# A change to a kernel

A Trainium2 kernel in Tile. Each change is traced through the code before it is run; then its result is given, and at the end why.

## The inputs

From the reference program:

~~~python
D_MODEL = 1024
BATCH = 1
SEQ = 1024
DEPTH = 1
D_CONV = 512
CONV_K = 3
N_HEADS = 8
HEAD_DIM = 64
D_ATTN = N_HEADS * HEAD_DIM
N_IDX_HEADS = 8
IDX_DIM = 64
TOPK_MAX = 256
Q_BLOCK = 128
N_BUCKETS = 32
MAX_EXACT = 16
MAX_DISTANCE = 128
D_FF = -(-8 * D_MODEL // (3 * 256)) * 256
EPS = 1e-6
PROJ_SIZES = (
    D_CONV, D_CONV, D_CONV,
    D_ATTN, HEAD_DIM, HEAD_DIM,
    N_IDX_HEADS * IDX_DIM, IDX_DIM,
    N_IDX_HEADS,
    D_MODEL, D_MODEL,
)
N_PROJ = int(sum(PROJ_SIZES))
PROJ_SPLITS = [int(v) for v in np.cumsum(PROJ_SIZES)[:-1]]
DEPTH_2 = 2
N_A = DEPTH_2 // 2
N_B = DEPTH_2 - N_A
EXPAND = 2
A_WIDTH = EXPAND * D_MODEL
POOL_WINDOWS = (2, 4, 8, 16)
N_POOL_GROUPS = len(POOL_WINDOWS)
GROUP_WIDTH = A_WIDTH // N_POOL_GROUPS
N_HEADS_2 = D_MODEL // HEAD_DIM
N_KV_HEADS = max(1, N_HEADS_2 // 8)
GQA_GROUPS = N_HEADS_2 // N_KV_HEADS
B_WIDTH = N_HEADS_2 * HEAD_DIM
WINDOW = 128
BLOCK = 128
NEG_INF = -1e30
_drawn_inputs = setup_inputs
def setup_inputs(seed=0):
    out = dict(first_inputs(seed))
    for name, value in second_inputs(seed + 1).items():
        if name != "x":
            out[name + "_2"] = value
    return out
def setup_inputs(seed=0):
    import zlib
    import numpy as np
    out = dict(_drawn_inputs(seed))
    spreads = {}
    factors = {'b_gate': 8.0,
     'g_ffn': 4.18,
     'g_final': 2.687,
     'norm_g_2': 4.14,
     'ada_b_2': 3.817,
     'a_scale_2': 3.036,
     'kv_norm_g_2': 8.0,
     'kv_ada_b_2': 8.0,
     'b_sinks_2': 37.023,
     'rel_bias_2': 3.197}
    for name, (base, spread) in spreads.items():
        noise = np.random.default_rng([zlib.crc32(name.encode()), seed]).standard_normal(out[name].shape)
        drawn = base * np.exp(spread * noise) if base else spread * noise
        out[name] = __import__('jax').numpy.asarray(drawn.astype(out[name].dtype))
    for name, factor in factors.items():
        out[name] = (out[name] * factor).astype(out[name].dtype)
    return out
~~~

## The kernel

This version passes the check below. Parts that the changes do not touch are left out, as marked.

~~~python
import contextlib
import math
import numpy as np
import concourse.bacc as bacc
import concourse.bass as bass
import concourse.tile as tile
from concourse import mybir
from concourse.bass_utils import run_bass_kernel_spmd
F32 = mybir.dt.float32
F32R = mybir.dt.float32r
I32 = mybir.dt.int32
I16 = mybir.dt.int16
U16 = mybir.dt.uint16
AF = mybir.ActivationFunctionType
OP = mybir.AluOpType
PSUM = bass.MemoryType.PSUM
DRAM = bass.MemoryType.DRAM
T = 1024
D = 1024
KD = 8
NB = 8
P = 128
BIG = 1.0e30
HUGE = 3.0e38
EPS = 1.0e-6
NFF = 22
POOL_W = (2, 4, 8, 16)
WB = 4
LOAD_AHEAD = 5
SPLIT_AHEAD = 3
NU = 45
DSA_ORDER = [7, 6, 5, 4, 3, 2, 1, 0]
IDX_RATE = 8
WARM = 30
WARM_LOADS = 3
PV_LAG = 2
RATE = 0.75
CREDIT = 5000.0
SMALLS = 4
SQ, SP, SO, SD = 2, 2, 1, 3
CARRY = 0.0
PAIR_LAG = 4500.0
NORM_LAG = 2500.0
ADA_PACE = 2500.0
FFN_RATE = 0.88
FFN_LOADS = 6
VEC = {}
_o = 0
for _n, _w in (
    ("g_mix", 8), ("b_gate", 16), ("conv_w", 12), ("g_ffn", 8), ("g_final", 8),
    ("norm_g", 16), ("ada_b", 64), ("a_scale", 16), ("kv_norm_g", 8), ("final_g", 8),
    ("sinks", 16),
):
    VEC[_n] = (_o, _o + _w)
    _o += _w
NVEC = _o
NCST = 128 + 128 + 4 * 16
IN_CHUNKS = (
    [("iq", i) for i in range(4)] + [("ikk", 0), ("viw", 0)]
    + [(n, j) for j in range(4) for n in ("cc", "cx", "cb")]
    + [("ga", m) for m in range(8)] + [("gb", m) for m in range(8)]
    + [("q", i) for i in range(4)]
)
QUARTERS = ("a11", "a12", "a11", "s1", "a21", "a12", "a22")
class HL:
    def __init__(self, h, l):
        self.h = h
        self.l = l
    def __getitem__(self, idx):
        return HL(self.h[idx], self.l[idx])
class Quartered:
    def __init__(self, em):
        self.em = em
        self.part = {}
        self.raw = {}
        self.sums = [None] * 4
    def add(self, half):
        em = self.em
        for q in range(2):
            self.raw[q, half] = [em.u("hn") for _ in range(2)]
            t = [em.act("h") for _ in range(2)]
            self.part[q, half] = [t[j // 2][:, hs(j % 2)] for j in range(4)]
    def value(self, m, half):
        return self.raw[m // 4, half][m % 4 // 2][:, hs(m % 2)]
    def park(self, q, half):
        em = self.em
        self.parked = em.dp.tile([2, P, T], F32, name="parked")
        for j in range(2):
            em.nc.gpsimd.dma_start(out=self.parked[j], in_=self.raw[q, half][j])
    def restore(self, q, half):
        em = self.em
        self.part[q, half] = []
        for j in range(2):
            n = em.u("hn")
            em.nc.gpsimd.dma_start(out=n, in_=self.parked[j])
            t = em.act("h")
            em.split(t, n)
            self.part[q, half] += [t[:, hs(0)], t[:, hs(1)]]
    def __getitem__(self, m):
        return Tokens(self, m)
    def combine(self):
# ... lines 102 to 109 left out
        for i, a in ((1, (1, 1)), (2, (0, 1)), (0, (0, 0)), (3, (1, 0))):
# ... lines 111 to 113 left out
            for j in range(2):
                t = em.act("hs")
                em.split(t, r[a][j])
                em.flush(1)
                out += [t[:, hs(0)], t[:, hs(1)]]
                yield
            self.sums[i] = out
            del r[a]
class Tokens:
    def __init__(self, act, m):
        self.act = act
        self.m = m
    def __getitem__(self, s):
        return self.act.part[self.m // 4, s[1].start // 512][self.m % 4]
def f32(ap):
    return ap.bitcast(F32)
def hs(half):
    return slice(half * 512, half * 512 + 512)
class Weights:
    def __init__(self, em, plan):
        self.em = em
        self.plan = plan
        self.raw = {}
        self.done = {}
        self.pair = {}
        self.slots = []
        self.loads = LOAD_AHEAD
        self.pos = 0
        self.nraw = 0
        self.nsplit = 0
        self.reach = SPLIT_AHEAD
    def _load(self, i):
        key, ap, n = self.plan[i]
        if key[0] == "st":
            self.pair.setdefault(key[1], {}).update({a: self._quarter(b) for a, b in ap.items()})
            return
        t = self.em.wraw.tile([P, WB, P], F32, tag="wraw", name=f"wraw{i}")
        o = t[:, :n, :]
        if len(ap.shape) == 4:
            o = o.rearrange("p (m k) n -> p m k n", m=ap.shape[1])
        self.em.nc.sync.dma_start(out=o, in_=ap)
        self.raw[i] = t
    def _quarter(self, ap):
        t = self.slots.pop(0)
        self.em.nc.sync.dma_start(out=t.rearrange("p (k n) -> p k n", n=P), in_=ap)
        return t
    def _combine(self, f, i):
        gp = self.em.nc.gpsimd
        t = self.pair[f]
        t["ready"] = t.get("ready", 0) + 1
        if i == 2:
            s = self.em.wraw.tile([P, WB, P], F32, tag="wraw", name=f"sum{f}")
            t["s1"] = s.rearrange("p k n -> p (k n)")
            gp.tensor_tensor(t["s1"], t["a21"], t["a22"], op=OP.add)
            gp.tensor_tensor(t["a21"], t["a11"], t["a21"], op=OP.subtract)
        if t["ready"] == 3:
            gp.tensor_tensor(t["a11"], t["s1"], t["a11"], op=OP.subtract)
            gp.tensor_tensor(t["a12"], t["a12"], t["a11"], op=OP.subtract)
    def _split(self, i):
# ... lines 173 to 180 left out
        h = em.wspl.tile([P, WB, P], F32R, tag="wh", name=f"wh{i}")
        l = em.wspl.tile([P, WB, P], F32R, tag="wl", name=f"wl{i}")
# ... lines 183 to 192 left out
    def load_one(self):
        self._load(self.nraw)
        self.nraw += 1
    def _room(self, i):
        key, ap, n = self.plan[i]
        return key[0] != "st" or len(ap) <= len(self.slots)
# ... lines 199 to 213 left out
    def get(self, key):
        i = self.pos
        assert self.plan[i][0] == key, (self.plan[i][0], key)
        self.pos += 1
        self.ahead()
        w = self.done.pop(i)
        return w[:, : self.plan[i][2], :]
class Tally:
    def __init__(self, engine):
        self.engine = engine
        self.ns = 0.0
    def __getattr__(self, name):
        fn = getattr(self.engine, name)
        def call(out, *args, **kw):
            fast = out.dtype == I16 or name in ("tensor_copy", "tensor_scalar") and "accum_out" not in kw
            self.ns += 60 + (0.53 if fast else 1.06) * math.prod(out.shape[1:])
            return fn(out, *args, **kw)
        return call
class Emitter:
    def __init__(self, tc, A, dbg=None):
        self.tc = tc
        self.nc = tc.nc
        self.A = A
# ... lines 237 to 245 left out
    def u(self, name, dtype=F32):
        self.cnt += 1
        return self.up.tile([P, T], dtype, tag="u", name=f"{name}_{self.cnt}")
    def small(self, name, n, dtype=F32):
        self.cnt += 1
        return self.sp.tile([P, n], dtype, tag=f"s_{name}", name=f"{name}_{self.cnt}")
    def act(self, name):
        return HL(self.u(name + "h", F32R), self.u(name + "l", F32R))
    def phase(self, **tags):
        self.open.close()
        self.pools = {t: (self.open.enter_context(self.tc.tile_pool(name=f"ps_{t}_{self.cnt}", bufs=k, space=PSUM)), n)
                      for t, (n, k) in tags.items()}
    def ps(self, name, tag="ps"):
        self.cnt += 1
        pool, n = self.pools[tag]
        return pool.tile([P, 512 * n], F32, tag=tag, name=f"{name}_{self.cnt}")
    def mm(self, out, w, a, first, last):
        nc = self.nc
        nc.tensor.matmul(out, w.h, a.h, start=first, stop=False)
        nc.tensor.matmul(out, w.h, a.l, start=False, stop=False)
        nc.tensor.matmul(out, w.l, a.h, start=False, stop=last)
# ... lines 267 to 286 left out
    def chunk(self, *args):
        for _ in self.chunk_steps(*args):
            pass
    def defer(self, fn):
        self.late.append(fn)
    def flush(self, keep=0):
        while len(self.late) > keep:
            self.late.pop(0)()
    def split(self, dst, src):
        nc = self.nc
        nc.scalar.activation(dst.h, src, AF.Copy)
        self.defer(lambda: self.dve.tensor_tensor(dst.l, src, f32(dst.h), op=OP.subtract))
    def normed(self, ps, s=slice(0, T)):
        n = s.stop - s.start
        t = self.u("nd")[:, 0:n]
        if isinstance(ps, list):
            for half in range(2):
                self.dve.tensor_tensor(t[:, hs(half)], ps[half], self.rb[:, hs(half)], op=OP.mult)
        else:
            self.dve.tensor_tensor(t, ps[:, 0:n], self.rb[:, s], op=OP.mult)
        return t
    def split_heads(self, dst, src, scale=1.0):
        nc = self.nc
        e, o = slice(0, 64), slice(64, 128)
        nc.scalar.activation(dst.h[e], src[e], AF.Copy, scale=scale)
        nc.scalar.activation(dst.l[o], src[o], AF.Copy, scale=scale)
        def low():
            self.dve.scalar_tensor_tensor(dst.h[o], src[e], scale, f32(dst.h[e]), op0=OP.mult, op1=OP.subtract)
            self.dve.scalar_tensor_tensor(dst.l[e], src[o], scale, f32(dst.l[o]), op0=OP.mult, op1=OP.subtract)
        self.defer(low)
    def dots(self, out, q, hd, qs, k, ks, last=True):
        nc = self.nc
        t = q.l if hd % 2 else q.h
        r = slice(64, 128) if hd % 2 else slice(0, 64)
        nc.tensor.matmul(out, t[:, qs], k.h[:, ks], start=True, stop=False)
        nc.tensor.matmul(out, t[r, qs], k.l[r, ks], start=False, stop=last)
    def later(self, gen, queue="task", after=0.0):
        self.queues[queue].append([gen, self.clock + after])
    def step(self, queue, wait=True):
        q = self.queues[queue]
        while q and (q[0][1] <= self.clock or not wait):
            try:
                q[0][1] = self.clock + (next(q[0][0]) or 0.0)
                return True
            except StopIteration:
                q.pop(0)
        return False
    def beside(self, ns):
        self.clock += ns
        self.credit = max(min(self.credit, CARRY) + self.rate * ns - self.dve.ns, -CREDIT)
        while self.credit > 0:
            self.dve.ns = 0.0
            if not any(self.step(q) for q in self.queues):
                break
            self.credit -= self.dve.ns
        self.dve.ns = 0.0
    def finish(self, *queues):
        for q in queues or ("task",):
            while self.queues[q]:
                self.step(q, False)
        self.flush()
    def dump(self, name, ap, idx=None):
        if name in self.dbg:
            o = self.dbg[name]
            self.nc.sync.dma_start(out=o if idx is None else o[idx], in_=ap)
    def vec(self, name, i=0, n=1):
        a, b = VEC[name]
        return self.vecs[:, a + i : a + i + n]
    def sq_add(self, acc, src, first, scale=1.0, pool=False):
        nc = self.nc
        if first:
            nc.scalar.activation(acc, src, AF.Square, scale=scale)
        else:
            t = self.u("sq")[:, 0:512]
            nc.scalar.activation(t, src, AF.Square, scale=scale)
            (nc.gpsimd if pool else self.dve).tensor_tensor(acc, acc, t, op=OP.add)
    def warm(self):
        ps = self.ps("warm")
        for _ in range(WARM):
            self.nc.tensor.matmul(ps[:, 0:128], self.ones, self.ones, start=True, stop=True)
    def mean_cols(self, acc, v=None):
        nc = self.nc
        ps = self.ps("msq")
        for b in range(4):
            nc.tensor.matmul(ps[:, b : b + 1], acc[:, b * P : (b + 1) * P], self.ones[:, 0:1],
                             start=True, stop=True)
        if v is None:
            v = self.small("ms", 4)
        self.dve.tensor_scalar(v, ps[:, 0:4], 1.0 / D, None, op0=OP.mult)
        return v
    def rsqrt_eps(self, v):
        nc = self.nc
        r = self.small("rstd", 4)
        self.dve.tensor_scalar(r, v, EPS, None, op0=OP.add)
        nc.gpsimd.tensor_tensor(r, r, self.mhalf[:, 0:4], op=OP.pow)
        return r
    def bcast(self, r):
        nc = self.nc
        dg = self.u("diag")[:, 0:512]
        ps = self.ps("rb")[:, 0:512]
        self.dve.tensor_tensor(
            dg.rearrange("p (b q) -> p b q", q=P),
            self.ident.rearrange("p (o q) -> p o q", o=1).to_broadcast([P, 4, P]),
            r.rearrange("p (b o) -> p b o", o=1).to_broadcast([P, 4, P]),
            op=OP.mult)
        nc.tensor.matmul(ps, self.ones, dg, start=True, stop=True)
        return ps
    def apply(self, h, x, rb, scale, shift=None):
        nc = self.nc
        n = self.u("nrm")[:, 0:512]
        self.dve.scalar_tensor_tensor(n, x, scale, rb, op0=OP.mult, op1=OP.mult)
        if shift is None:
            nc.scalar.activation(h.h, n, AF.Copy)
            self.defer(lambda: self.dve.tensor_tensor(h.l, n, f32(h.h), op=OP.subtract))
        else:
            nc.scalar.activation(h.h, n, AF.Identity, bias=shift)
            self.defer(lambda: self.dve.scalar_tensor_tensor(h.l, n, shift, f32(h.h), op0=OP.add, op1=OP.subtract))
        self.flush(1)
# ... lines 405 to 418 left out
    def run(self):
        tc = self.tc
        with (
            tc.tile_pool(name="cp", bufs=1) as self.cp,
            tc.tile_pool(name="sp", bufs=SMALLS) as self.sp,
            tc.tile_pool(name="up", bufs=NU) as self.up,
            tc.tile_pool(name="wraw", bufs=LOAD_AHEAD - SPLIT_AHEAD + 1) as self.wraw,
            tc.tile_pool(name="wspl", bufs=SPLIT_AHEAD + 1) as self.wspl,
            tc.tile_pool(name="dp", bufs=1, space=DRAM) as self.dp,
# ... lines 428 to 434 left out
    def plan(self):
        A = self.A
        pl = []
        def add(key, ap, kts=None):
            kts = list(kts if kts is not None else range(ap.shape[1]))
            bi = 0
            for i in range(0, len(kts), WB):
                n = min(WB, len(kts) - i)
                pl.append((key + (bi,), ap[:, kts[i] : kts[i] + n, :], n))
                bi += 1
# ... lines 445 to 463 left out
        for half in range(2):
            for m in range(0 if half else 2, 8):
                add(("wo", m), A["w_out"][m])
        def plain(half, f):
            for i in range(f, f + 2):
                add(("fg", i), A["w_ffn_gate"][i])
                add(("fu", i), A["w_ffn_up"][i])
        def quarters(f, *idx):
            for i in idx:
                k0, k1 = slice(0, 4), slice(4, 8)
                gate, up = A["w_ffn_gate"][f], A["w_ffn_up"][f]
                aps = ({"a11": gate[:, k0]}, {"a12": gate[:, k1]}, {"a21": up[:, k0], "a22": up[:, k1]})
                pl.append((("st", f, i), aps[i] if i < 3 else {}, WB))
        def down(f):
            for m in range(0, 8, 2):
                ap = A["w_ffn_down"][m : m + 2, :, f : f + 2, :].rearrange("m p k n -> p m k n")
                pl.append((("fd", f, m), ap, WB))
# ... lines 481 to 510 left out
        for half in range(2):
# ... lines 512 to 514 left out
                add(("bz", c), A["b_w_in"][8 + c])
        for c in range(4, 8):
            add(("bz", c), A["b_w_in"][8 + c])
        for c in range(8):
            add(("bq", c), A["b_w_in"][c])
        for half in range(2):
            for m in range(8):
                add(("bo", m), A["b_w_out"][m])
        return pl
    def setup(self):
        nc, A = self.nc, self.A
        self.cst = self.cp.tile([P, NCST], F32, name="cst")
        self.vecs = self.cp.tile([P, NVEC], F32, name="vecs")
        self.ident = self.cst[:, 0:128]
        self.flip = self.cst[:, 128:256]
        self.corr = self.cst[:, 256:320]
        self.ones = self.cp.tile([P, P], F32, name="ones")
        self.dve.memset(self.ones, 1.0)
        self.mhalf = self.cp.tile([P, 8], F32, name="mhalf")
        self.dve.memset(self.mhalf, -0.5)
        self.ada = self.cp.tile([P, 64], F32, name="ada")
        self.mod = self.cp.tile([P, 24], F32, name="mod")
    def block_one(self):
        nc, A = self.nc, self.A
        x = [self.u(f"x{m}") for m in range(KD)]
        dense = dict(ps=(2, 4))
        s0, s1 = hs(0), hs(1)
        nc.gpsimd.dma_start(out=self.vecs, in_=A["vec"])
        for m in range(KD):
            nc.sync.dma_start(out=x[m][:, s0], in_=A["x"][m][:, s0])
            if m < WARM_LOADS:
                self.W.load_one()
        nc.gpsimd.dma_start(out=self.cst, in_=A["cst"])
        iq = [self.act("iq") for _ in range(4)]
        self.phase(ps=(1, 8))
        h = [self.act("h") for _ in range(KD)]
        acc = self.u("ssq")
        self.rb = self.u("rb")
        self.warm()
        def scaled(half, m):
            s = hs(half)
            g = self.vec("g_mix", m)
            nc.scalar.activation(h[m].h[:, s], x[m][:, s], AF.Copy, scale=g)
            self.dve.scalar_tensor_tensor(h[m].l[:, s], x[m][:, s], g, f32(h[m].h[:, s]),
                                           op0=OP.mult, op1=OP.subtract)
        def rstd(half):
            s = hs(half)
            r = self.rsqrt_eps(self.mean_cols(acc[:, s]))
            yield
            nc.scalar.activation(self.rb[:, s], self.bcast(r), AF.Copy)
# ... lines 565 to 567 left out
        for kt in range(KD):
# ... lines 569 to 573 left out
            if kt == 2:
                self.W.reach = SPLIT_AHEAD
            nc.sync.dma_start(out=x[kt][:, s1], in_=A["x"][kt][:, s1])
            if kt > 3:
                for m in (2 * kt - 8, 2 * kt - 7):
# ... lines 579 to 582 left out
        def iq_half(i):
            outs[i, 1] = self.ps("iq")
            self.chunk(outs[i, 1], ("iq", i), h, range(8), (1,))
        def heads(i, half):
            s = hs(half)
            self.split_heads(iq[i][:, s], self.normed(outs.pop((i, half)), s))
        iq_half(0)
# ... lines 590 to 616 left out
        self.spill = self.dp.tile([16, P, T], F32, name="spill")
        for m in range(8):
            ps = self.ps("ga")
            self.chunk(ps, ("ga", m), h, range(8))
            ga = self.normed(ps)
            self.defer(lambda t=ga, m=m: nc.scalar.activation(t, t, AF.Sigmoid, bias=self.vec("b_gate", m)))
            ps = self.ps("ba")
            self.chunk(ps, ("ba", m), y, range(4))
            self.dve.tensor_tensor(ga, ga, ps, op=OP.mult)
            self.dump("gaya", ga, m)
            nc.gpsimd.dma_start(out=self.spill[m], in_=ga)
            for i in range(4 if m == 7 else 0):
                ps = self.ps("q")
# ... lines 630 to 637 left out
            def gate(t=gb, m=m):
                nc.scalar.activation(t, t, AF.Sigmoid, bias=self.vec("b_gate", 8 + m))
                nc.scalar.dma_start(out=self.spill[8 + m], in_=t)
            self.defer(gate)
        self.flush()
        self.finish("rest")
        del h, y
        for b in range(NB):
# ... lines 646 to 650 left out
    def block_one_end(self, at):
        nc, A = self.nc, self.A
        ga = [None] * 8
        gb = [None] * 8
        def reload(m):
            ga[m] = self.u("rga")
            gb[m] = self.u("rgb")
            nc.gpsimd.dma_start(out=ga[m], in_=self.spill[m])
            nc.gpsimd.dma_start(out=gb[m], in_=self.spill[8 + m])
# ... lines 660 to 682 left out
        for half in range(2):
# ... lines 684 to 689 left out
            for m in range(8):
# ... lines 691 to 697 left out
                self.dump("x1", x[m][:, s], (m, slice(None), s))
            self.finish()
            if half == 1:
                del mg
            h.add(half)
            self.later(self.norm(h, x, half, acc, self.vec("g_ffn", 0, 8)), after=1300)
        return self.ffn(x, h)
    def ffn(self, x, h):
        nc, A = self.nc, self.A
        s0, s1 = hs(0), hs(1)
        def plain(f, t, half):
            s = hs(half)
            ps = self.ps("fg")
            self.chunk(ps, ("fg", f), h, range(8), (half,))
            sg = self.u("sg")[:, 0:512]
            nc.scalar.activation(sg, ps, AF.Silu)
            ps = self.ps("fu")
            self.chunk(ps, ("fu", f), h, range(8), (half,))
            self.dve.tensor_tensor(sg, sg, ps, op=OP.mult)
            self.split(t[:, s], sg)
        def down(f, g, halves):
            for m0 in range(0, 8, 2):
                w = self.W.get(("fd", f, m0))
                self.flush()
                for i in range(2):
                    m = m0 + i
                    for half in halves:
                        s = hs(half)
                        ps = self.ps("fd")
                        for j in range(2):
# ... lines 728 to 731 left out
        def product(f, i, ps, act, between=None):
            w = self.W.get(("st", f, i))
            self.flush()
            if between:
                between()
            for j in range(4):
                self.mm(ps, w[:, j, :], act[j], j == 0, j == 3)
            self.beside(4 * 640)
        room = [self.u("room") for _ in range(5)]
        room = [t[:, hs(half)] for t in room for half in range(2)]
        self.W.slots += room[:4]
        self.W.loads = FFN_LOADS
        def spot(f, i):
            return room[4 + (i + 2 * f) % 4]
        def first(f):
            self.flush()
            a, b = self.ps("p0"), self.ps("p1")
            product(f, 0, a, h.part[0, 0])
            nc.scalar.activation(spot(f, 0), a, AF.Copy)
            product(f, 1, b, h.part[1, 0])
            return b
        def rest(f, b):
            dve = self.dve
            gate, up = (spot(f, 0), spot(f, 2)), (spot(f, 1), spot(f, 3))
            ps = [self.ps(f"p{i}") for i in range(2, 4)]
            product(f, 2, ps[0], h.sums[1])
            dve.tensor_tensor(up[0], gate[0], ps[0], op=OP.add)
            dve.tensor_tensor(gate[0], gate[0], b, op=OP.add)
            nc.scalar.activation(gate[0], gate[0], AF.Silu)
            product(f, 3, ps[1], h.sums[0])
            dve.tensor_tensor(gate[1], up[0], ps[1], op=OP.add)
            ps = [self.ps(f"p{i}") for i in range(4, 7)]
            product(f, 4, ps[0], h.sums[2])
            dve.tensor_tensor(up[1], gate[1], ps[0], op=OP.add)
            dve.tensor_tensor(up[0], up[0], ps[0], op=OP.add)
            product(f, 5, ps[1], h.part[1, 1])
            dve.tensor_tensor(gate[1], gate[1], ps[1], op=OP.add)
            nc.scalar.activation(gate[1], gate[1], AF.Silu)
            r = self.act("g")
            def times(half):
                dve.tensor_tensor(gate[half], gate[half], up[half], op=OP.mult)
                self.split(r[:, hs(half)], gate[half])
            product(f, 6, ps[2], h.sums[3], lambda: times(1))
            dve.tensor_tensor(up[0], up[0], ps[2], op=OP.add)
            times(0)
            return r
        def both(f):
            g = [self.act("g") for _ in range(2)]
            for half in range(2):
                for i in range(2):
                    plain(f + i, g[i], half)
                yield g
        def add_down(f, g):
            for _ in down(f, g, (0, 1)):
                pass
        for g in both(0):
            self.finish()
        self.rate = FFN_RATE
        del h.part[0, 1]
        t = first(2)
        add_down(0, g)
        self.finish("sums")
        self.later(self.ada_vectors(room[8], room[9]), "rest")
        g = []
        for f in range(2, NFF - 2):
            g.append(rest(f, t))
            if f < NFF - 3:
                t = first(f + 1)
                if f % 2:
                    add_down(f - 1, g)
                    g = []
        h.sums = t = None
        h.restore(0, 1)
        tail = both(NFF - 2)
        g2 = next(tail)
        add_down(NFF - 4, g)
        self.finish("rest")
        self.rate = RATE
        self.W.loads = LOAD_AHEAD
        self.W.slots = room = None
        acc = self.u("ssq")
        acg = self.u("ssg")
        h2 = [self.act("h") for _ in range(KD)]
        for half in range(2):
            for m, s in down(NFF - 2, g2, (half,)):
                self.sq_add(acc[:, s], x[m][:, s], m == 0, pool=True)
                self.sq_add(acg[:, s], x[m][:, s], m == 0, scale=self.vec("g_final", m), pool=True)
            self.finish()
            self.later(self.norm_pair(h2, x, half, acc, acg), after=3000)
            next(tail, None)
        return x, h2
    def norm_pair(self, h, x, half, acc, acg):
        nc = self.nc
        s = hs(half)
        v = self.small("ms2", 8)
        self.mean_cols(acc[:, s], v[:, 0:4])
# ... lines 828 to 832 left out
        self.dve.tensor_scalar(r[:, 4:8], r[:, 4:8], EPS, None, op0=OP.add)
        nc.gpsimd.tensor_tensor(r, r, self.mhalf, op=OP.pow)
        r1 = r[:, 0:4]
        r12 = self.small("rstd12", 4)
# ... lines 837 to 839 left out
        for m in range(KD):
            self.apply(h[m][:, s], x[m][:, s], rb2, self.modg[:, m : m + 1], self.ada[:, m : m + 1])
            yield
        self.later(self.rescale(x, s, r1), "lazy")
    def rescale(self, x, s, r1):
        nc = self.nc
        rb1 = self.bcast(r1)
        for m in range(KD):
            self.dve.scalar_tensor_tensor(x[m][:, s], x[m][:, s], self.vec("g_final", m), rb1,
                                           op0=OP.mult, op1=OP.mult)
            self.dump("y1", x[m][:, s], (m, slice(None), s))
            yield
    def index_keys(self, ps):
# ... lines 853 to 861 left out
        self.dve.tensor_tensor(k.l[o], t[o], f32(k.h[o]), op=OP.subtract)
        nc.gpsimd.dma_start(out=k.h[e], in_=k.h[o])
        nc.gpsimd.dma_start(out=k.l[e], in_=k.l[o])
        self.k = k
        return ik
    def index_scores(self, iq, ik, viw):
        nc = self.nc
        iw = self.cp.tile([P, NB, 8], F32, name="iwt")
# ... lines 870 to 879 left out
        for b in (0, 1):
            nc.gpsimd.memset(self.pen[b], 0.0)
            nc.gpsimd.affine_select(out=self.pen[b][:, b * P :], in_=self.pen[b][:, b * P :],
                                    pattern=[[-1, P]], compare_op=OP.is_ge, fill=BIG, base=0,
                                    channel_multiplier=1)
        yield
        for b in range(2, NB):
            L = P * (b + 1)
            sc = self.pen[b]
            for hd in range(8):
# ... lines 890 to 900 left out
                yield
            nc.gpsimd.affine_select(out=sc[:, b * P :], in_=sc[:, b * P :], pattern=[[-1, P]],
                                    compare_op=OP.is_ge, fill=-HUGE, base=0, channel_multiplier=1)
            self.dump("score%d" % b, sc)
        self.later(self.topk(), "rest")
    def topk(self):
# ... lines 907 to 909 left out
        cp = self.cp
# ... lines 911 to 914 left out
        cnt = cp.tile([P, n], F32, name="tk_cnt")
        want = cp.tile([P, n], F32, name="tk_want")
        sgn = cp.tile([P, n], F32, name="tk_sgn")
        pre = cp.tile([P, 2 * n], F32, name="tk_pre")
        cand = cp.tile([P, n], F32, name="tk_cand")
        ge = cp.tile([P, n], F32, name="tk_ge")
        bits = cp.tile([P, 2 * n], I32, name="tk_bits")
        alt = cp.tile([P, n], F32, name="tk_alt")
        for j, b in enumerate(blocks):
            L = P * (b + 1)
# ... lines 925 to 929 left out
        for j, b in enumerate(blocks):
            L = P * (b + 1)
# ... lines 932 to 939 left out
        for half, top in enumerate((14, 15)):
            p = pre[:, half * n : half * n + n]
            if half:
                for j, b in enumerate(blocks):
                    L = P * (b + 1)
# ... lines 945 to 951 left out
            for bit in range(top, -1, -1):
                self.dve.tensor_scalar(cand, p, float(1 << bit), None, op0=OP.add)
                for j, b in enumerate(blocks):
                    L = P * (b + 1)
# ... lines 956 to 965 left out
        thr = cp.tile([P, n], F32, name="tk_thr")
        self.dve.tensor_tensor(thr, bits[:, 0:n].bitcast(F32), sgn, op=OP.mult)
        for j, b in enumerate(blocks):
            L = P * (b + 1)
# ... lines 970 to 990 left out
        rows = [self.bias_rows("ra", self.A["rel_bias"], self.A["sel"][0], None, 8),
                self.bias_rows("rb", self.A["rel_bias_2"], self.A["sel"][1], self.A["band"], 16)]
        for r in rows:
            next(r)
        def chunk(ps, key):
            for _ in self.chunk_steps(ps, key, h, range(8)):
                for _ in range(IDX_RATE):
                    next(idx, None)
# ... lines 999 to 1023 left out
    def bias_rows(self, name, rel, sel, mask, heads):
# ... lines 1025 to 1038 left out
        dr = self.dp.tile([heads, 384], F32, name=name + "dr")
        nc.gpsimd.dma_start(out=dr, in_=ro[0:heads, 0:384])
        yield dr
    def bias_load(self, dr, heads):
        out = []
        for h0 in range(0, heads, 4):
            t = self.u("bt")
            src = bass.AP(tensor=dr.tensor, offset=dr.offset + h0 * 384, ap=[[1, P], [384, 4], [1, 256]])
            self.nc.sync.dma_start(out=t.rearrange("p (h c) -> p h c", c=256), in_=src)
            out.append(t)
        return out
# ... lines 1050 to 1070 left out
    def transposes(self, s_of, cols):
        nc = self.nc
        self.flush()
        t = self.u("pt", F32R)
        pt = HL(t[:, 0:512], t[:, 512:1024])
        ps = self.ps("pt", "pt")
        for i in range(4):
            o = (i % 2) * 256 + (i // 2) * P
            nc.tensor.transpose(ps[:, o : o + P], s_of[i][:, cols], self.ident)
        self.split(pt, ps)
        return pt
    def pv(self, po, v, pt, first, last):
        for par in range(2):
            self.mm(po, v[par], pt[:, par * 256 : par * 256 + 256], first and par == 0, last and par == 1)
    def dsa(self, q, k):
        nc, A = self.nc, self.A
        flip = self.cp.tile([P, P], F32R, name="flipr")
# ... lines 1088 to 1098 left out
        def dots(n, i):
            b, hg = items[n]
            t = st[n]
            L = P * (b + 1)
# ... lines 1103 to 1116 left out
        def least(n, i):
            b = items[n][0]
            t = st[n]
            L = P * (b + 1)
# ... lines 1121 to 1128 left out
            self.dve.tensor_tensor_reduce(s, t["ps"][:, :L], self.pen[b], 1.0, HUGE, op0=OP.add, op1=OP.min,
                                          accum_out=t["mn"][:, i : i + 1])
        def exp(n, i):
            t = st[n]
            c = slice(i, i + 1)
            nc.scalar.activation(t["s"][i], t["s"][i], AF.Exp, bias=t["mn"][:, c], scale=-1.0, accum_out=t["den"][:, c])
        def scale(n, i):
            t = st[n]
            c = slice(i, i + 1)
            self.dve.reciprocal(t["den"][:, c], t["den"][:, c])
            nc.gpsimd.tensor_scalar(t["s"][i], t["s"][i], t["den"][:, c], 1.0, op0=OP.mult, op1=OP.mult)
        at = {dots: 0, exp: 0, scale: 0}
        def upto(fn, end):
            while at[fn] < min(end, len(heads)):
                at[fn] += 1
                fn(*heads[at[fn] - 1])
        def score(end):
            while at[dots] < min(end, len(heads)):
                c = at[dots]
                upto(dots, c + 1)
                self.flush()
                least(*heads[c])
                upto(exp, c)
                upto(scale, c - 1)
        waiting = []
        def use():
            n, kb, pt = waiting.pop(0)
            b, hg = items[n]
            if kb == 0:
                st[n]["po"] = self.ps("po", "po")[:, 0:256]
            po = st[n]["po"]
            self.pv(po, v[kb], pt, kb == 0, kb == b)
            if kb == b:
                for i in range(2):
                    self.split(q[2 * hg + i][:, b * P : (b + 1) * P], po[:, i * P : (i + 1) * P])
                st[n] = None
        score(8)
        for n, (b, hg) in enumerate(items):
            upto(exp, 4 * n + 4)
            upto(scale, 4 * n + 4)
            for kb in range(b + 1):
                waiting.append((n, kb, self.transposes(st[n]["s"], slice(kb * P, (kb + 1) * P))))
                score(8 + 4 * n + -(-4 * (kb + 1) // (b + 1)))
                self.flush()
                if len(waiting) > PV_LAG:
                    use()
        while waiting:
            use()
        self.flush()
        for i in range(4):
            self.dump("attn", f32(q[i].h), i)
        return q
    def ada_vectors(self, c, w):
        nc, A = self.nc, self.A
        parts = self.cp.tile([P, 128], F32, name="adap")
        w = [w[:, 0:256], w[:, 256:512]]
        n = 256
        def load(i):
            half, row, q = i // 128, i // 2 % 64, i % 2
            o = half * 512 + q * 256
            nc.sync.dma_start(out=w[q], in_=A["ada_w"][row][:, o : o + 256])
        for i in range(n):
            if i % 128 == 0:
                nc.gpsimd.dma_start(out=c, in_=A["c"][:, i * 4 : i * 4 + 512].to_broadcast([P, 512]))
                nc.scalar.activation(c, c, AF.Silu)
                load(i)
                load(i + 1)
                yield 2 * ADA_PACE
            q = i % 2
            self.dve.tensor_tensor_reduce(w[q], w[q], c[:, q * 256 : q * 256 + 256], 1.0, 0.0, op0=OP.mult, op1=OP.add,
                                           accum_out=parts[:, i % 128 : i % 128 + 1])
            if i % 128 < 126:
                load(i + 2)
            if q:
                yield ADA_PACE
            if i == 127:
                self.dve.tensor_tensor(self.ada, parts[:, 0::2], parts[:, 1::2], op=OP.add)
        self.dve.tensor_tensor(parts[:, 0::2], parts[:, 0::2], parts[:, 1::2], op=OP.add)
        self.dve.tensor_tensor(self.ada, self.ada, parts[:, 0::2], op=OP.add)
        self.dve.tensor_tensor(self.ada, self.ada, self.vec("ada_b", 0, 64), op=OP.add)
        for i, (g, o) in enumerate(((self.vec("norm_g", 0, 8), 8), (self.vec("norm_g", 8, 8), 32),
                                    (self.vec("kv_norm_g", 0, 8), 56))):
            self.dve.scalar_tensor_tensor(self.mod[:, i * 8 : i * 8 + 8], self.ada[:, o : o + 8], 1.0, g,
                                           op0=OP.add, op1=OP.mult)
        self.modg = self.cp.tile([P, 8], F32, name="modg")
        self.dve.tensor_tensor(self.modg, self.mod[:, 0:8], self.vec("g_final", 0, 8), op=OP.mult)
    def block_two(self, x, h):
        nc, A = self.nc, self.A
        gate0 = self.ada[:, 16:24]
        self.phase(ps=(2, 4))
        us = [self.u("uu") for _ in range(4)]
        zs = [self.u("zs") for _ in range(2)]
        def pooled(g, uu):
            w = POOL_W[g]
            src = uu
            step = 1
            while step < w:
                t = self.u("ws")
                self.dve.tensor_copy(t[:, 0:step], src[:, 0:step])
                self.dve.tensor_tensor(t[:, step:], src[:, step:], src[:, : T - step], op=OP.add)
                src = t
                step *= 2
            self.dve.tensor_tensor(src[:, 0:16], src[:, 0:16], self.corr[:, g * 16 : g * 16 + 16], op=OP.mult)
            t = self.act("p")
            self.dve.scalar_tensor_tensor(uu, src, 1.0 / w, uu, op0=OP.mult, op1=OP.subtract)
            self.split(t, uu)
            return t
        def value(g, i):
            ps = self.ps("au")
            self.chunk(ps, ("au", g, i), h, range(8))
            uu = self.u("uu")
            nc.scalar.activation(uu, ps, AF.Copy)
            return pooled(g, uu)
        def silu(g, i):
            ps = self.ps("az")
            self.chunk(ps, ("az", g, i), h, range(8))
            z = self.u("zs")
            nc.scalar.activation(z, ps, AF.Silu)
            zs.append(z)
        p = []
        for half in range(2):
            s = hs(half)
            for i in range(4):
                ps = self.ps("au")
                self.chunk(ps, ("au", 0, i), h, range(8), (half,))
                nc.scalar.activation(us[i][:, s], ps[:, 0:512], AF.Copy)
                if half == 1:
                    p.append(pooled(0, us[i]))
                    us[i] = None
            for i in range(2):
                ps = self.ps("az")
                self.chunk(ps, ("az", 0, i), h, range(8), (half,))
                nc.scalar.activation(zs[i][:, s], ps[:, 0:512], AF.Silu)
            self.finish()
        for g in range(4):
            while len(p) < 4:
                p.append(value(g, len(p)))
            while len(zs) < 2:
                silu(g, len(zs))
            G = []
            for i in range(4):
                ps = self.ps("ag")
                self.chunk(ps, ("ag", g, i), p, range(4))
                t = self.act("G")
                z = zs[i]
                self.dve.scalar_tensor_tensor(z, ps, self.vec("a_scale", g * 4 + i), z, op0=OP.mult, op1=OP.mult)
                self.split(t, z)
                G.append(t)
                if i < 2:
                    silu(g, i + 2)
            zs = []
            p = []
            if g < 3:
                p.append(value(g + 1, 0))
                self.finish("task", "lazy")
                for m in range(8):
                    ps = self.ps("ao")
                    self.chunk(ps, ("ao", g, m), G, range(4))
                    self.dve.scalar_tensor_tensor(x[m], ps, gate0[:, m : m + 1], x[m], op0=OP.mult, op1=OP.add)
        del h, p, z
        hk = {}
        done = set()
        acc = self.u("ssq")
        h = [self.act("h") for _ in range(KD)]
        self.xsp = self.dp.tile([8, P, T], F32, name="xsp")
        for half in range(2):
            s = hs(half)
            for m in range(8):
                ps = self.ps("ao")
                self.chunk(ps, ("ao", 3, m), G, range(4), (half,))
                self.dve.scalar_tensor_tensor(x[m][:, s], ps[:, 0:512], gate0[:, m : m + 1], x[m][:, s],
                                               op0=OP.mult, op1=OP.add)
                self.sq_add(acc[:, s], x[m][:, s], m == 0, pool=True)
                self.dump("x2", x[m][:, s], (m, slice(None), s))
                nc.gpsimd.dma_start(out=self.xsp[m][:, s], in_=x[m][:, s])
            self.later(self.norm_kv(h, hk, x, half, acc, done), after=1500)
        kd = [self.act("kd") for _ in range(2)]
        vf = self.u("vf")
        self.zsp = self.dp.tile([P, NB, 8, P], F32, name="zsp")
        def gate(c, halves):
            ps = self.ps("bz")
            self.chunk(ps, ("bz", c), h, range(8), halves)
            z = self.u("zs")
            n = 512 * len(halves)
            nc.scalar.activation(z[:, 0:n], ps[:, 0:n], AF.Silu)
            nc.scalar.dma_start(out=self.zsp[:, halves[0] * 4 : halves[0] * 4 + n // P, c, :],
                                in_=z[:, 0:n].rearrange("p (b q) -> p b q", q=P))
        for half in range(2):
# ... lines 1317 to 1322 left out
            for c in range(2):
                r = slice(64 * c, 64 * c + 64)
                self.split(kd[c][r, hs(half)], ps[r, 0:512])
            ps = self.ps("kv")
            self.chunk(ps, ("kv", 1), acts, range(8), (0,))
            nc.scalar.activation(vf[:, hs(half)], ps[:, 0:512], AF.Copy)
            while half not in done:
                self.step("task", False)
            self.flush()
            for c in range(4):
                gate(c, (half,))
        self.finish()
        for c in range(2):
            r, o = slice(64 * c, 64 * c + 64), slice(64 - 64 * c, 128 - 64 * c)
            nc.gpsimd.dma_start(out=kd[c].h[o], in_=kd[c].h[r])
            nc.gpsimd.dma_start(out=kd[c].l[o], in_=kd[c].l[r])
        del acts, x
        for c in range(4, 8):
# ... lines 1341 to 1349 left out
        for t in raw:
            ps = self.ps("flip")
            for half in range(2):
                nc.tensor.matmul(ps[:, hs(half)], self.flip, t[:, hs(half)], start=True, stop=True)
            b = self.u("bias")
            nc.scalar.activation(b, ps, AF.Copy)
            bias.append(b)
        del raw
        nsink = self.small("nsink", 16)
        self.dve.tensor_scalar(nsink, self.vec("sinks", 0, 16), -1.0, None, op0=OP.mult)
        self.phase(ps=(2, 4))
        q = []
# ... lines 1362 to 1368 left out
        x = {}
        gate1 = self.ada[:, 40:48]
        acc = self.u("ssq")
        def out_steps(half, tag):
            s = hs(half)
            def load(m):
                x[m] = self.u("xr")[:, 0:512]
                nc.sync.dma_start(out=x[m], in_=self.xsp[m][:, s])
            load(0)
            for m in range(8):
                if m < 7:
                    load(m + 1)
                t = x[m]
                ps = self.ps("bo", tag)
# ... lines 1383 to 1389 left out
        self.phase(ps=(2, 4))
        self.later(self.norm_out(None, 0, acc))
        for _ in out_steps(1, "ps"):
            pass
        self.finish()
        self.later(self.norm_out(x, 1, acc))
        self.finish()
    def norm_kv(self, h, hk, x, half, acc, done):
        nc = self.nc
# ... lines 1399 to 1421 left out
        nc, A = self.nc, self.A
# ... lines 1423 to 1458 left out
        def scores(i, hd):
            return st[i]["S"][:, hd * 256 : hd * 256 + st[i]["L"]]
        def least(i, par):
            t = st[i]
            L, h0 = t["L"], t["h0"]
            for j in range(2):
                hd = par + 2 * j
                bt = bias[h0 // 4][:, hd * 256 + 256 - L : hd * 256 + 256]
                self.dve.tensor_tensor_reduce(scores(i, hd), t["ps"][:, j * 256 : j * 256 + L], bt, 1.0,
                                              nsink[:, h0 + hd : h0 + hd + 1], op0=OP.add, op1=OP.min,
                                              accum_out=t["mn"][:, hd : hd + 1])
            if par == 1:
                self.dve.tensor_tensor(t["es"], t["mn"], nsink[:, h0 : h0 + 4], op=OP.subtract)
        def exps(i, par):
            t = st[i]
            for hd in (par, par + 2):
                s = scores(i, hd)
                nc.scalar.activation(s, s, AF.Exp, bias=t["mn"][:, hd : hd + 1], scale=-1.0,
                                     accum_out=t["den"][:, hd : hd + 1])
            if par == 1:
                nc.scalar.activation(t["es"], t["es"], AF.Exp)
        def scale(i):
            b, g, quad = items[i]
            t = st[i]
            if g == 0 and quad == 0:
                zt[b] = self.u("zb")
                nc.sync.dma_start(out=zt[b].rearrange("p (c q) -> p c q", q=P), in_=self.zsp[:, b, :, :])
            den = t["den"]
            self.dve.tensor_tensor(den, den, t["es"], op=OP.add)
            self.dve.reciprocal(den, den)
            for hd in range(4):
                s = scores(i, hd)
                nc.gpsimd.tensor_scalar(s, s, den[:, hd : hd + 1], 1.0, op0=OP.mult, op1=OP.mult)
        def turn(i, k):
            if k * P < st[i]["L"]:
                st[i][k] = self.transposes([scores(i, hd) for hd in range(4)], slice(k * P, (k + 1) * P))
        def weighted(i):
            b, g, quad = items[i]
            t = st[i]
            t["po"] = po = self.ps("po", "po")[:, 0:256]
            k0, m = t["k0"] // P, t["L"] // P
            for k in range(m):
                self.pv(po, v[g][k0 + k], t[k], k == 0, k == m - 1)
        def gated(i):
            b, g, quad = items[i]
            c = g * 4 + quad * 2
            z = zt[b][:, c * P : c * P + 256]
            self.dve.tensor_tensor(z, z, st[i]["po"], op=OP.mult)
            st[i] = None
            for j in range(2):
                self.split(q[c + j][:, b * P : (b + 1) * P], z[:, j * P : (j + 1) * P])
# ... lines 1510 to 1512 left out
            def at(fn, i, *args):
                if 0 <= i < n:
                    fn(i, *args)
# ... lines 1516 to 1537 left out
def emit(tc, dbg=None, **A):
    Emitter(tc, A, dbg).run()
def _pack(w):
    k, n = w.shape
    return np.ascontiguousarray(w.reshape(k // P, P, n // P, P).transpose(2, 1, 0, 3))
def _cols(v):
    v = np.asarray(v).reshape(-1)
    return v.reshape(-1, P).T
def _buckets(n):
    n = np.maximum(n, 0)
    large = 16 + (np.log(np.maximum(n, 1) / 16) / math.log(128 / 16) * 16).astype(np.int32)
    return np.where(n < 16, n, np.minimum(large, 31)).astype(np.int32)
# ... lines 1550 to 1575 left out
    parts = {}
# ... lines 1577 to 1579 left out
        parts[n] = w[:, o : o + s]
# ... lines 1581 to 1602 left out
    ada = np.concatenate([ada_w_2[0].T, ada_w_2[1].T, kv_ada_w_2.T], axis=0)
    a["ada_w"] = np.ascontiguousarray(ada).reshape(64, P, D)
    a["c"] = np.ascontiguousarray(c_2).reshape(1, D)
    vec = np.concatenate(
        [_cols(g_mix), _cols(b_gate), _cols(conv_w[0]), _cols(g_ffn), _cols(g_final), _cols(norm_g_2),
         _cols(ada_b_2), _cols(kv_ada_b_2), _cols(a_scale_2), _cols(kv_norm_g_2), _cols(final_g_2),
         np.broadcast_to(np.asarray(b_sinks_2).reshape(1, 16), (P, 16))], axis=1)
# ... lines 1610 to 1614 left out
def kernel(**inputs):
    arrays = layout(**{k: np.asarray(v) for k, v in inputs.items()})
    nc = bacc.Bacc("TRN2", target_bir_lowering=False, num_devices=1)
    aps = {n: nc.dram_tensor(n, v.shape, mybir.dt.from_np(v.dtype), kind="ExternalInput").ap()
           for n, v in arrays.items()}
    aps["out"] = nc.dram_tensor("out", (KD, P, T), F32, kind="ExternalOutput").ap()
    with tile.TileContext(nc) as tc:
        emit(tc, **aps)
    r = run_bass_kernel_spmd(nc, [arrays], core_ids=[0])
    out = np.asarray(r.results[0]["out"]).reshape(D, T)
    return np.ascontiguousarray(out.T).reshape(1, T, D)
~~~

## The check

Each version is built for the chip and then run in the instruction-level simulator with its race detector on. The run must end, and the outputs must be finite and agree with the reference within bounds. A version can fail by a data race, a semaphore race, a deadlock, NaN or inf, wrong values, a read of memory that it has not written, or a refusal by the build. The simulator fills memory that was never written with NaN and refuses most reads of bytes that still belong to an earlier tile. Tile gives a tile its slot at its first write; tiles of one tag take their slots in the order in which the code first writes them, while other ready work may be reordered; a deadlock over slots is found when the kernel is built. The race detector takes semaphore waits and drains, with what follows from them, as order. Queue order serves between TensorE's matmuls and transposes, except in the row-tile case below; on another engine it does not order a compute instruction's write after an earlier compute instruction's read, whatever the distance. It also counts as data races, when nothing orders them, two engines on one PSUM bank and 32-partition quadrant, reads included; two matmuls from different row tiles of one tiling mode into one bank and quadrant; and two Pool instructions in which different Q7 cores both read or both write the same 16 partitions, the cores being counted from each operand's start partition. A wait on an engine's compute instruction covers its earlier compute instructions. Most reads of SBUF or PSUM bytes last written under another tensor's name are refused, padding included.

## Change 1, to the kernel above

~~~diff
--- before.py
+++ after.py
@@ -41,7 +41,7 @@
 CARRY = 0.0
 PAIR_LAG = 4500.0
 NORM_LAG = 2500.0
-ADA_PACE = 2500.0
+ADA_PACE = 4000.0
 FFN_RATE = 0.88
 FFN_LOADS = 6
 VEC = {}
@@ -533,6 +533,7 @@
         self.mhalf = self.cp.tile([P, 8], F32, name="mhalf")
         self.dve.memset(self.mhalf, -0.5)
         self.ada = self.cp.tile([P, 64], F32, name="ada")
+        self.adap = self.cp.tile([P, 128], F32, name="adap")
         self.mod = self.cp.tile([P, 24], F32, name="mod")
     def block_one(self):
         nc, A = self.nc, self.A
@@ -791,7 +792,7 @@
         t = first(2)
         add_down(0, g)
         self.finish("sums")
-        self.later(self.ada_vectors(room[8], room[9]), "rest")
+        self.later(self.ada_vectors(range(24), room[8], room[9]), "rest")
         g = []
         for f in range(2, NFF - 2):
             g.append(rest(f, t))
@@ -1178,40 +1179,28 @@
         for i in range(4):
             self.dump("attn", f32(q[i].h), i)
         return q
-    def ada_vectors(self, c, w):
+    def ada_vectors(self, rows, c, w):
         nc, A = self.nc, self.A
-        parts = self.cp.tile([P, 128], F32, name="adap")
-        w = [w[:, 0:256], w[:, 256:512]]
-        n = 256
-        def load(i):
-            half, row, q = i // 128, i // 2 % 64, i % 2
-            o = half * 512 + q * 256
-            nc.sync.dma_start(out=w[q], in_=A["ada_w"][row][:, o : o + 256])
-        for i in range(n):
-            if i % 128 == 0:
-                nc.gpsimd.dma_start(out=c, in_=A["c"][:, i * 4 : i * 4 + 512].to_broadcast([P, 512]))
-                nc.scalar.activation(c, c, AF.Silu)
-                load(i)
-                load(i + 1)
-                yield 2 * ADA_PACE
-            q = i % 2
-            self.dve.tensor_tensor_reduce(w[q], w[q], c[:, q * 256 : q * 256 + 256], 1.0, 0.0, op0=OP.mult, op1=OP.add,
-                                           accum_out=parts[:, i % 128 : i % 128 + 1])
-            if i % 128 < 126:
-                load(i + 2)
-            if q:
+        for half in range(2):
+            nc.gpsimd.dma_start(out=c, in_=A["c"][:, hs(half)].to_broadcast([P, 512]))
+            nc.scalar.activation(c, c, AF.Silu)
+            for i in rows:
+                nc.gpsimd.dma_start(out=w, in_=A["ada_w"][i][:, hs(half)])
                 yield ADA_PACE
-            if i == 127:
-                self.dve.tensor_tensor(self.ada, parts[:, 0::2], parts[:, 1::2], op=OP.add)
-        self.dve.tensor_tensor(parts[:, 0::2], parts[:, 0::2], parts[:, 1::2], op=OP.add)
-        self.dve.tensor_tensor(self.ada, self.ada, parts[:, 0::2], op=OP.add)
-        self.dve.tensor_tensor(self.ada, self.ada, self.vec("ada_b", 0, 64), op=OP.add)
+                o = half * 64 + i
+                self.dve.tensor_tensor_reduce(w, w, c, 1.0, 0.0, op0=OP.mult, op1=OP.add,
+                                               accum_out=self.adap[:, o : o + 1])
+        a, b = rows.start, rows.stop
+        self.dve.tensor_tensor(self.ada[:, a:b], self.adap[:, a:b], self.adap[:, 64 + a : 64 + b], op=OP.add)
+        self.dve.tensor_tensor(self.ada[:, a:b], self.ada[:, a:b], self.vec("ada_b", a, b - a), op=OP.add)
         for i, (g, o) in enumerate(((self.vec("norm_g", 0, 8), 8), (self.vec("norm_g", 8, 8), 32),
                                     (self.vec("kv_norm_g", 0, 8), 56))):
-            self.dve.scalar_tensor_tensor(self.mod[:, i * 8 : i * 8 + 8], self.ada[:, o : o + 8], 1.0, g,
-                                           op0=OP.add, op1=OP.mult)
-        self.modg = self.cp.tile([P, 8], F32, name="modg")
-        self.dve.tensor_tensor(self.modg, self.mod[:, 0:8], self.vec("g_final", 0, 8), op=OP.mult)
+            if a <= o < b:
+                self.dve.scalar_tensor_tensor(self.mod[:, i * 8 : i * 8 + 8], self.ada[:, o : o + 8], 1.0, g,
+                                               op0=OP.add, op1=OP.mult)
+        if a == 0:
+            self.modg = self.cp.tile([P, 8], F32, name="modg")
+            self.dve.tensor_tensor(self.modg, self.mod[:, 0:8], self.vec("g_final", 0, 8), op=OP.mult)
     def block_two(self, x, h):
         nc, A = self.nc, self.A
         gate0 = self.ada[:, 16:24]
@@ -1260,6 +1249,8 @@
                 self.chunk(ps, ("az", 0, i), h, range(8), (half,))
                 nc.scalar.activation(zs[i][:, s], ps[:, 0:512], AF.Silu)
             self.finish()
+        t = self.u("ada")
+        self.later(self.ada_vectors(range(24, 64), t[:, 0:512], t[:, 512:1024]), "rest")
         for g in range(4):
             while len(p) < 4:
                 p.append(value(g, len(p)))
@@ -1286,6 +1277,7 @@
                     self.chunk(ps, ("ao", g, m), G, range(4))
                     self.dve.scalar_tensor_tensor(x[m], ps, gate0[:, m : m + 1], x[m], op0=OP.mult, op1=OP.add)
         del h, p, z
+        self.finish("rest")
         hk = {}
         done = set()
         acc = self.u("ssq")
~~~

### Trace

1. The diff, hunk by hunk.
   - `ADA_PACE` goes from 2500.0 to 4000.0, a pacing number only.
   - `setup` gains `self.adap`, a [P,128] F32 tile in pool `cp`. It has the name and size of the old local `parts`.
   - `ffn` queues `ada_vectors(range(24), room[8], room[9])` on "rest".
   - `ada_vectors` is rewritten. It loads one 512-wide row half per trip, on the Pool queue instead of sync, into a single `w`. It sums and derives only `rows`.
   - `block_two` takes one more `u` tile ("ada") and queues rows 24..63 on "rest".
   - `block_two` adds `self.finish("rest")` after `del h, p, z`.

2. `ADA_PACE` reaches only `yield ADA_PACE`, which `step` adds to `self.clock`. `finish` calls `step(q, False)`, which ignores the clock, so a slower pace cannot leave a generator unfinished. This closes at once.

3. `self.adap`: `cp` held the same 512 bytes per partition before, so space does not grow. Are all its columns written before they are read? With `o = half * 64 + i`, call one writes 0..23 and 64..87. It reads `adap[:, 0:24]` and `adap[:, 64:88]`. Call two writes 24..63 and 88..127, and reads exactly those. Every read column has its `accum_out` first, under the same tile.

4. Rows by hand for call one.
   - Half 0, i=0 loads `A["ada_w"][0][:, 0:512]`; i=23 is the last of that half. Half 1 loads columns 512..1023.
   - `c` is loaded from `A["c"][:, hs(half)]`, columns 0..511 and then 512..1023. The old slices at i=0 and i=128 started at 0 and 512, so the values match.
   - `layout` makes `ada_w` (64, P, D), so a row half is [128,512], equal to `w`.
   - The old code made four 256-wide partial sums per row and this makes two of 512. The full dot product over 1024 is the same up to rounding.

5. Buffer reuse inside the generator: one `w` is written by DMA, then read and overwritten by `tensor_tensor_reduce(w, w, c, ...)`, then loaded again. Can the next load overtake the reduce? All three name the same tile's bytes, and Tile derives both the wait of the reduce on the DMA and the wait of the next DMA on the reduce. For `c`, the reload at half 1 follows reduces that read `c`, and Silu is traced after the load. Those edges are Tile's as well. The in-place operands cover identical ranges, so no shifted overlap arises.

6. Is the Pool-queue DMA legal? It moves F32 to F32 without transpose, DRAM to SBUF, on 128 partitions. The Trainium skill's DMA page reserves only transpose for the sync and scalar queues. The page also warns that the software path can be starved by DVE two-port modes; that costs time rather than correctness. A Pool DMA waiting on the DVE reduce cannot close a loop, since that reduce needs only what is traced before it.

7. The derived vectors.
   - Call one has a=0, b=24, so `a <= o < b` admits only o=8. `mod[:, 0:8]` is written, then `modg` reads it.
   - Call two has a=24, b=64 and admits 32 and 56, giving `mod[:, 8:24]`. `modg` is not created twice.
   - `self.vec("ada_b", 24, 40)` addresses columns 24..63 of a 64-wide field.

8. Readers against writers.
   - `norm_pair` reads `self.modg` and `ada[:, m]` for m below 8. It is queued after `self.finish("rest")` in `ffn`, so call one is complete.
   - `gate0` is `ada[:, 16:24]`, also from call one.
   - `gate1` is `ada[:, 40:48]`, taken after the new `finish("rest")`.
   - `norm_kv` is partly left out, but it is queued after the new `finish("rest")`, so whatever it reads of rows 24..63 is traced after its writes.
   - No printed line between `ffn` and that finish reads columns 24 and up.

9. Does `room` outlive call one? `room[8]` and `room[9]` are the halves of the fifth room tile. Slots use `room[:4]` and `spot` uses 4..7. `finish("rest")` precedes `room = None`. No overlap exists.

10. Slots of tag `u`: can the extra tile exceed `NU = 45`? The count here takes the strict reading, in which a Python name holds a slot.
    - In the `g` loop at i=3: x 8, h 16, p 8 (four hi/lo pairs), zs 4, G 8, ada 1, which makes 45. It fits exactly.
    - At the fourth `value` for g≥1: x 8, h 16, old G 8, old z 1, p 6, uu 1, last sum 1, new pair 2, ada 1, which makes 44.
    - At the second `silu` for g≥1: 8+16+8+1+8+2+1, which makes 44.
    - At the first G pair for g≥1, old G is gone except the pair held by `t`: 8+16+8+2+2+1+2+1, which makes 40.

11. Could something else hold a slot, such as `self.rb`, taken from `u` in `block_one`? The passing FFN supplies a bound: x 8, three parts 12, four sums 16, room 5, two `g` pairs 4, which makes 45 already. A lingering `rb` would make 46 there under the same reading, so it is not held by then.
    The `diag` tile of a lazy `rescale` at g=0 is transient. During the i=3 chunk the count is 43 before the last G pair, so `diag` makes 44, and its release needs only its matmul. This closes with no slack to spare.

12. Lifetime of the new tile: the name `t` is rebound to a G pair, but the generator's views `c` and `w` keep the tile, as the views of `room` did. It ends at `finish("rest")`, before `acc` and the 16 tiles of the new `h` are taken. Its first write is the `c` DMA at its first step; the `w` half is written by DMA before its reduce reads it. No stale or NaN bytes are read.

13. Weighing: no fault was found. The riskiest new access is the extra `u` tile in the group loop, closed by the sum 8+16+8+4+8+1 = 45 against `NU = 45`, and by `self.finish("rest")` standing ahead of the next `h`. The late rows 24..63 are closed by that same line. The forecast is a pass, with a residual risk of a slot deadlock from left-out holders.

Verdict before the run: it passes the check (chance of passing: 85 in 100).

### Result

The version passed the check.

## Why change 1 passed

A near version read memory that it had not written, or went out of bounds:

~~~text
RuntimeError: Attempt to read data for sbuf tensor adap_7665 (id: 974) accessed memory that's uninitialized
~~~

From that version to this one (the hunks that bear on the fault; 5 others are left out):

~~~diff
--- before.py
+++ after.py
@@ -1179,38 +1180,26 @@
             self.dump("attn", f32(q[i].h), i)
         return q
-    def ada_vectors(self, c, w):
+    def ada_vectors(self, rows, c, w):
         nc, A = self.nc, self.A
-        parts = self.cp.tile([P, 128], F32, name="adap")
-        w = [w[:, 0:256], w[:, 256:512]]
-        n = 256
-        def load(i):
-            half, row, q = i // 128, i // 2 % 64, i % 2
-            o = half * 512 + q * 256
-            nc.sync.dma_start(out=w[q], in_=A["ada_w"][row][:, o : o + 256])
-        for i in range(0):
-            if i % 128 == 0:
-                nc.gpsimd.dma_start(out=c, in_=A["c"][:, i * 4 : i * 4 + 512].to_broadcast([P, 512]))
-                nc.scalar.activation(c, c, AF.Silu)
-                load(i)
-                load(i + 1)
-                yield 2 * ADA_PACE
-            q = i % 2
-            self.dve.tensor_tensor_reduce(w[q], w[q], c[:, q * 256 : q * 256 + 256], 1.0, 0.0, op0=OP.mult, op1=OP.add,
-                                           accum_out=parts[:, i % 128 : i % 128 + 1])
-            if i % 128 < 126:
-                load(i + 2)
-            if q:
+        for half in range(2):
+            nc.gpsimd.dma_start(out=c, in_=A["c"][:, hs(half)].to_broadcast([P, 512]))
+            nc.scalar.activation(c, c, AF.Silu)
+            for i in rows:
+                nc.gpsimd.dma_start(out=w, in_=A["ada_w"][i][:, hs(half)])
                 yield ADA_PACE
-            if i == 127:
-                self.dve.tensor_tensor(self.ada, parts[:, 0::2], parts[:, 1::2], op=OP.add)
-        self.dve.tensor_tensor(parts[:, 0::2], parts[:, 0::2], parts[:, 1::2], op=OP.add)
-        self.dve.tensor_tensor(self.ada, self.ada, parts[:, 0::2], op=OP.add)
-        self.dve.tensor_tensor(self.ada, self.ada, self.vec("ada_b", 0, 64), op=OP.add)
+                o = half * 64 + i
+                self.dve.tensor_tensor_reduce(w, w, c, 1.0, 0.0, op0=OP.mult, op1=OP.add,
+                                               accum_out=self.adap[:, o : o + 1])
+        a, b = rows.start, rows.stop
+        self.dve.tensor_tensor(self.ada[:, a:b], self.adap[:, a:b], self.adap[:, 64 + a : 64 + b], op=OP.add)
+        self.dve.tensor_tensor(self.ada[:, a:b], self.ada[:, a:b], self.vec("ada_b", a, b - a), op=OP.add)
         for i, (g, o) in enumerate(((self.vec("norm_g", 0, 8), 8), (self.vec("norm_g", 8, 8), 32),
                                     (self.vec("kv_norm_g", 0, 8), 56))):
-            self.dve.scalar_tensor_tensor(self.mod[:, i * 8 : i * 8 + 8], self.ada[:, o : o + 8], 1.0, g,
-                                           op0=OP.add, op1=OP.mult)
-        self.modg = self.cp.tile([P, 8], F32, name="modg")
-        self.dve.tensor_tensor(self.modg, self.mod[:, 0:8], self.vec("g_final", 0, 8), op=OP.mult)
+            if a <= o < b:
+                self.dve.scalar_tensor_tensor(self.mod[:, i * 8 : i * 8 + 8], self.ada[:, o : o + 8], 1.0, g,
+                                               op0=OP.add, op1=OP.mult)
+        if a == 0:
+            self.modg = self.cp.tile([P, 8], F32, name="modg")
+            self.dve.tensor_tensor(self.modg, self.mod[:, 0:8], self.vec("g_final", 0, 8), op=OP.mult)
     def block_two(self, x, h):
         nc, A = self.nc, self.A
~~~

The place where this could most easily break is the accumulator `adap`, which is now shared by two calls that each fill part of it. The rule, from the check and the message, is that most reads of memory never written are refused.

The near version shows the break. Its `for i in range(0):` runs no trip, so no `accum_out=parts[...]` is ever issued. The additions after the loop still read `parts[:, 0::2]` and `parts[:, 1::2]`. The message names `adap_7665` as uninitialized, which is that tile's name; likely the first of those additions is the refused read. `self.ada` was unwritten there too, since its first write stood under `if i == 127`.

In this version `for half in range(2)` and `for i in rows` run 48 reductions for `range(24)` and 80 for `range(24, 64)`. With `o = half * 64 + i` the first call writes columns 0 to 23 and 64 to 87, the second 24 to 63 and 88 to 127. Each call's sum reads only `self.adap[:, a:b]` and `self.adap[:, 64 + a : 64 + b]`, exactly its own columns. `self.ada[:, a:b]` is written before the bias is added to it.

The late columns reach their readers in time because `self.finish("rest")` stands before `norm_kv` is queued, and `gate1` is taken later still.

On a chip. No chip run of this version is shown, and a pass in the simulator leaves that open.

The trace in hindsight. The forecast was right. Step 3 decided it: the columns written and read agree for both calls, which is the property the near version lacked. Step 8 covers the readers. The counts recompute: 8+16+8+4+8+1 = 45 in step 10, and 8+12+16+5+4 = 45 in step 11.

Step 11 infers that `self.rb` holds no slot from the passing FFN total. That inference rests on a strict holding rule and on left-out lines, and step 13 kept it as a residual risk. The pass settles that the extra `u` tile causes no slot deadlock in this build. Step 8 also rested partly on `norm_kv`, whose body is left out; the pass settles that no unwritten column is read there.

To carry over. When a reduction into an accumulator tile is split into calls over row ranges, list the columns each call writes through `accum_out` and check that its sums read only those. Check also that the loop makes its trips and that the queue is finished before the later columns are read.
